# A change to a kernel

A Trainium2 kernel in Tile. Each change is traced through the code before it is run; then its result is given, and at the end why.

## The reference

~~~python
import math
import jax, jax.numpy as jnp
from jax import lax
import numpy as np
D_MODEL = 1024
BATCH = 1
SEQ = 1024
DEPTH = 2
N_MIXERS = 2
CONV_EXPAND = 2
CONV_WIDTH = D_MODEL * CONV_EXPAND
CONV_K = 3
HEAD_DIM = 64
HEADS_PER_GROUP = D_MODEL // HEAD_DIM
DILATED_GROUPS = ((128, 1), (512, 4), (2048, 16))
N_GROUPS = len(DILATED_GROUPS)
ATTN_WIDTH = HEADS_PER_GROUP * HEAD_DIM
QKV_COLS = N_GROUPS * 3 * ATTN_WIDTH
BLOCK = 128
N_BUCKETS = 32
MAX_DISTANCE = 2048
EPS = 1e-6
N_CONV_LAYERS = (DEPTH + 1) // 2
N_ATTN_LAYERS = DEPTH // 2
kernel_name = "hybrid_shortconv_dilated_attn_trunk"
def rms_norm(x, g):
    xf = x.astype(jnp.float32)
    y = xf * lax.rsqrt(jnp.mean(xf * xf, axis=-1, keepdims=True) + EPS)
    return (y * g.astype(jnp.float32)).astype(x.dtype)
def t5_bucket(dist):
    max_exact = N_BUCKETS // 2
    d = jnp.maximum(dist, 1).astype(jnp.float32)
    large = max_exact + (jnp.log(d / max_exact) / math.log(MAX_DISTANCE / max_exact)
                         * (N_BUCKETS - max_exact)).astype(jnp.int32)
    large = jnp.minimum(large, N_BUCKETS - 1)
    return jnp.where(dist < max_exact, dist, large)
def short_conv_mixer(h, w_in, w_conv, w_out):
    S = h.shape[1]
    proj = h @ w_in
    b_gate, c_gate, u, z = jnp.split(proj, 4, axis=-1)
    v = c_gate * u
    vp = jnp.pad(v, ((0, 0), (CONV_K - 1, 0), (0, 0)))
    conv = sum(w_conv[k] * vp[:, k:k + S] for k in range(CONV_K))
    y = b_gate * conv * jax.nn.silu(z)
    return y @ w_out
def dilated_group_attention(q, k, v, bias_tab, window, dilation):
    B, S, H, Dh = q.shape
    L = S // dilation
    nb = -(-L // BLOCK)
    Lp = nb * BLOCK
    span = window // dilation
    def to_sub(t):
        t = t.reshape(B, L, dilation, H, Dh).transpose(0, 2, 3, 1, 4)
        t = jnp.pad(t, ((0, 0), (0, 0), (0, 0), (0, Lp - L), (0, 0)))
        return t.reshape(B, dilation, H, nb, BLOCK, Dh)
    def band(t):
        prev = jnp.pad(t, ((0, 0), (0, 0), (0, 0), (1, 0), (0, 0), (0, 0)))[:, :, :, :-1]
        return jnp.concatenate([prev, t], axis=4)
    qs = to_sub(q)
    kb = band(to_sub(k))
    vb = band(to_sub(v))
    logits = jnp.einsum('brhnqd,brhnkd->brhnqk', qs, kb).astype(jnp.float32) * (HEAD_DIM ** -0.5)
    a = jnp.arange(BLOCK)[:, None]
    kk = jnp.arange(2 * BLOCK)[None, :]
    step = BLOCK + a - kk
    blk = jnp.arange(nb)[:, None, None]
    key_pos = (blk - 1) * BLOCK + kk[None]
    valid = (step >= 0) & (step <= span) & (key_pos >= 0)
    bucket = t5_bucket(jnp.clip(step, 0, span) * dilation)
    bias = bias_tab.astype(jnp.float32)[bucket].transpose(2, 0, 1)[:, None]
    logits = jnp.where(valid, logits + bias, -jnp.inf)
    lse = jax.nn.logsumexp(logits, axis=-1)
    probs = jnp.exp(logits - lse[..., None])
    out = jnp.einsum('brhnqk,brhnkd->brhnqd', probs.astype(v.dtype), vb)
    out = out.reshape(B, dilation, H, Lp, Dh)[:, :, :, :L]
    out = out.transpose(0, 3, 1, 2, 4).reshape(B, S, H, Dh)
    lse = lse.reshape(B, dilation, H, Lp)[:, :, :, :L]
    lse = lse.transpose(0, 3, 1, 2).reshape(B, S, H)
    return out, lse
def dilated_attention_mixer(h, w_in, q_gain, k_gain, w_out, rel_bias):
    B, S, _ = h.shape
    proj = h @ w_in
    qkv = proj[..., :QKV_COLS].reshape(B, S, N_GROUPS, 3, HEADS_PER_GROUP, HEAD_DIM)
    z = proj[..., QKV_COLS:]
    outs, lses = [], []
    for g, (window, dilation) in enumerate(DILATED_GROUPS):
        q = rms_norm(qkv[:, :, g, 0], q_gain[g])
        k = rms_norm(qkv[:, :, g, 1], k_gain[g])
        bias_g = rel_bias[:, g * HEADS_PER_GROUP:(g + 1) * HEADS_PER_GROUP]
        o, l = dilated_group_attention(q, k, qkv[:, :, g, 2], bias_g, window, dilation)
        outs.append(o)
        lses.append(l)
    alpha = jax.nn.softmax(jnp.stack(lses, axis=0), axis=0)
    o = jnp.sum(alpha[..., None] * jnp.stack(outs, axis=0).astype(jnp.float32), axis=0)
    y = o.reshape(B, S, ATTN_WIDTH).astype(h.dtype) * jax.nn.silu(z)
    return y @ w_out
def setup_inputs(seed: int = 0) -> dict:
    key = jax.random.key(seed)
    ks = jax.random.split(key, 12)
    f32 = jnp.float32
    nc, na = N_CONV_LAYERS, N_ATTN_LAYERS
    x = jax.random.normal(ks[0], (BATCH, SEQ, D_MODEL), f32)
    conv_norm = 1.0 + 0.1 * jax.random.normal(ks[1], (nc, D_MODEL), f32)
    conv_w_in = jax.random.normal(ks[2], (nc, D_MODEL, 4 * CONV_WIDTH), f32) * D_MODEL ** -0.5
    conv_w = jax.random.normal(ks[3], (nc, CONV_K, CONV_WIDTH), f32) * CONV_K ** -0.5
    conv_w_out = jax.random.normal(ks[4], (nc, CONV_WIDTH, D_MODEL), f32) * CONV_WIDTH ** -0.5
    attn_norm = 1.0 + 0.1 * jax.random.normal(ks[5], (na, D_MODEL), f32)
    attn_w_in = jax.random.normal(ks[6], (na, D_MODEL, QKV_COLS + ATTN_WIDTH), f32) * D_MODEL ** -0.5
    attn_q_gain = 1.0 + 0.1 * jax.random.normal(ks[7], (na, N_GROUPS, HEAD_DIM), f32)
    attn_k_gain = 1.0 + 0.1 * jax.random.normal(ks[8], (na, N_GROUPS, HEAD_DIM), f32)
    attn_w_out = jax.random.normal(ks[9], (na, ATTN_WIDTH, D_MODEL), f32) * ATTN_WIDTH ** -0.5
    rel_bias = 0.5 * jax.random.normal(ks[10], (N_BUCKETS, N_GROUPS * HEADS_PER_GROUP), f32)
    return {"x": x, "conv_norm": conv_norm, "conv_w_in": conv_w_in, "conv_w": conv_w,
            "conv_w_out": conv_w_out, "attn_norm": attn_norm, "attn_w_in": attn_w_in,
            "attn_q_gain": attn_q_gain, "attn_k_gain": attn_k_gain, "attn_w_out": attn_w_out,
            "rel_bias": rel_bias}
def reference(x, conv_norm, conv_w_in, conv_w, conv_w_out, attn_norm, attn_w_in,
              attn_q_gain, attn_k_gain, attn_w_out, rel_bias):
    for i in range(DEPTH):
        j = i // N_MIXERS
        if i % N_MIXERS == 0:
            h = rms_norm(x, conv_norm[j])
            x = x + short_conv_mixer(h, conv_w_in[j], conv_w[j], conv_w_out[j])
        else:
            h = rms_norm(x, attn_norm[j])
            x = x + dilated_attention_mixer(h, attn_w_in[j], attn_q_gain[j], attn_k_gain[j],
                                            attn_w_out[j], rel_bias)
    return x
_drawn_inputs = setup_inputs
def setup_inputs(seed=0):
    import zlib
    import numpy as np
    out = dict(_drawn_inputs(seed))
    spreads = {}
    factors = {'attn_norm': 4.017, 'attn_q_gain': 8.0, 'attn_k_gain': 8.0}
    for name, (base, spread) in spreads.items():
        noise = np.random.default_rng([zlib.crc32(name.encode()), seed]).standard_normal(out[name].shape)
        drawn = base * np.exp(spread * noise) if base else spread * noise
        out[name] = __import__('jax').numpy.asarray(drawn.astype(out[name].dtype))
    for name, factor in factors.items():
        out[name] = (out[name] * factor).astype(out[name].dtype)
    return out
~~~

## The kernel

This version passes the check below.

~~~python
import math
from contextlib import ExitStack
import numpy as np
import concourse.bass as bass
import concourse.tile as tile
from concourse import mybir
from concourse._compat import with_exitstack
F32 = mybir.dt.float32
F32R = mybir.dt.float32r
I32 = mybir.dt.int32
AF = mybir.ActivationFunctionType
OP = mybir.AluOpType
AX = mybir.AxisListType
PSUM = bass.MemoryType.PSUM
DRAM = bass.MemoryType.DRAM
P = 128
D = 1024
S = 1024
KT = D // P
HALF = 512
E = 2048
NE = E // P
H = 16
HP = H // 2
G = 3
EPS = 1e-6
NEG = -1.0e30
@with_exitstack
def trunk(ctx: ExitStack, tc: tile.TileContext, a, out):
    nc = tc.nc
    consts = ctx.enter_context(tc.tile_pool(name="consts", bufs=1))
    dram = ctx.enter_context(tc.tile_pool(name="dram", bufs=1, space=DRAM))
    bigp = ctx.enter_context(tc.tile_pool(name="bigp", bufs=1))
    wp = ctx.enter_context(tc.tile_pool(name="wp", bufs=4))
    def const(name, shape):
        t = consts.tile(shape, F32, name=name)
        nc.gpsimd.dma_start(t, a[name])
        return t
    def load_w(src, n=1024):
        lo = wp.tile([P, 1024], F32R, name="wlo", tag="wlo", bufs=3)[:, :n]
        hi = wp.tile([P, 1024], F32R, name="whi", tag="whi", bufs=3)[:, :n]
        raw = wp.tile([P, 1024], F32, name="wraw", tag="wraw", bufs=2)[:, :n]
        nc.sync.dma_start(raw, src)
        nc.scalar.activation(hi, raw, AF.Copy)
        nc.vector.tensor_tensor(lo, raw, hi.bitcast(F32), op=OP.subtract)
        return hi, lo
    def rsqrt(pool, src, n, name, y=None):
        if y is None:
            y = pool.tile([P, n], F32, name=name, tag=name)
        t = pool.tile([P, n], F32, name=name + "t", tag=name + "t")
        nc.vector.tensor_scalar(y.bitcast(I32), src.bitcast(I32), -0.5, 1597463007.0, op0=OP.mult, op1=OP.add)
        for _ in range(3):
            nc.vector.tensor_tensor(t, y, y, op=OP.mult)
            nc.vector.scalar_tensor_tensor(t, t, -0.5, src, op0=OP.mult, op1=OP.mult)
            nc.vector.scalar_tensor_tensor(y, t, 1.5, y, op0=OP.add, op1=OP.mult)
        return y
    g1 = const("conv_norm", [P, KT])
    ident = const("ident", [P, P])
    ones = consts.tile([P, 1], F32, name="ones")
    nc.gpsimd.memset(ones, 1.0)
    ms2 = consts.tile([P, 24], F32, name="ms2")
    sqacc = consts.tile([P, S], F32, name="sqacc")
    def mean_square(pool, acc, ps, n, view):
        for j in range(n):
            nc.tensor.matmul(ps[:, j:j + 1], view(acc, j), ones, start=True, stop=True)
    bigs = ExitStack()
    big = bigs.enter_context(tc.tile_pool(name="big", bufs=1))
    h = big.tile([P, KT, 2, S], F32R, name="h", tag="big")
    y32 = bigp.tile([P, NE, S], F32, name="y32", tag="big")
    x1d = dram.tile([KT, P, S], F32, name="x1d")
    vecd = dram.tile([G, H, 512], F32, name="vecd")
    sk0 = dram.tile([H, P * 385], F32, name="sk0")
    sk1 = dram.tile([H, P * 385], F32, name="sk1")
    sk2 = dram.tile([H, P * 257], F32, name="sk2")
    szd = dram.tile([HP, P, S], F32, name="szd")
    yd = dram.tile([HP, P, S], F32, name="yd")
    od = dram.tile([HP, S, 2, 132], F32, name="od")
    with tc.tile_pool(name="rp", bufs=1) as rp, tc.tile_pool(name="cps", bufs=7, space=PSUM) as cps, \
            tc.tile_pool(name="cst", bufs=1, space=PSUM) as cst:
        R = rp.tile([P, S], F32, name="R")
        R2 = rp.tile([P, S], F32, name="R2")
        def load_x(hf):
            cs = slice(hf * HALF, hf * HALF + HALF)
            for kt in range(KT):
                xt = y32[:, 8 + kt, cs]
                nc.sync.dma_start(xt, a["x"][hf, kt])
                hi, lo = h[:, kt, 0, cs], h[:, kt, 1, cs]
                nc.scalar.activation(hi, xt, AF.Copy, scale=g1[:, kt:kt + 1])
                nc.vector.scalar_tensor_tensor(lo, xt, g1[:, kt:kt + 1], hi.bitcast(F32), op0=OP.mult,
                                               op1=OP.subtract)
        def squares(hf):
            cs = slice(hf * HALF, hf * HALF + HALF)
            nc.scalar.activation(sqacc[:, cs], y32[:, 8, cs], AF.Square)
            for kt in range(1, KT):
                sq = y32[:, kt, cs]
                nc.scalar.activation(sq, y32[:, 8 + kt, cs], AF.Square)
                nc.gpsimd.tensor_tensor(sqacc[:, cs], sqacc[:, cs], sq, op=OP.add)
        def row_stats(hf):
            cs = slice(hf * HALF, hf * HALF + HALF)
            ps = cst.tile([P, HALF], F32, name="st", tag="st")
            mean_square(cp, sqacc, ps, 4, lambda t, j: t[:, hf * HALF + j * P:hf * HALF + (j + 1) * P])
            ms = cp.tile([P, 4], F32, name="ms", tag="ms")
            nc.vector.tensor_scalar(ms, ps[:, :4], 1.0 / D, EPS, op0=OP.mult, op1=OP.add)
            rt = rsqrt(cp, ms, 4, "rt")
            pb = cst.tile([P, HALF], F32, name="st", tag="st")
            for j in range(4):
                nc.tensor.transpose(pb[:, j * P:(j + 1) * P], rt[:, j:j + 1].to_broadcast([P, P]), ident)
            nc.scalar.activation(R[:, cs], pb, AF.Copy)
            nc.scalar.activation(R2[:, cs], R[:, cs], AF.Square)
        cw = const("conv_w", [P, NE, 3])
        g2 = const("attn_norm", [P, KT])
        def tables(vp, v):
            if v == 0:
                nc.gpsimd.dma_start(rel[:32], a["rel_bias"])
                nc.gpsimd.memset(rel[32:33], NEG)
            oh = vp.tile([33, 512], F32, name="oh", tag="oh", bufs=1)
            nc.gpsimd.dma_start(oh, a["onehot"][v])
            pv = cst.tile([P, HALF], F32, name="st", tag="st")
            nc.tensor.matmul(pv[:H], rel[:, v * H:(v + 1) * H], oh, start=True, stop=True)
            vs = vp.tile([H, 512], F32, name="vs", tag="vs", bufs=1)
            nc.scalar.activation(vs, pv[:H], AF.Copy)
            nc.gpsimd.dma_start(vecd[v], vs)
        def skew(v, h0):
            sk, w = ((sk0, 384), (sk1, 384), (sk2, 256))[v]
            nc.gpsimd.dma_start(sk[h0:h0 + 4].rearrange("h (i m) -> i h m", m=w + 1)[:, :, :w],
                                vecd[v, h0:h0 + 4][None, :, :w].to_broadcast([P, 4, w]))
        with tc.tile_pool(name="cp", bufs=2) as cp:
            rel = cp.tile([33, G * H], F32, name="rel", tag="rel", bufs=1)
            for e in range(NE):
                if e == 1:
                    for v in range(G):
                        tables(cp, v)
                elif 2 <= e < 14:
                    skew((e - 2) // 4, 4 * ((e - 2) % 4))
                vb = cp.tile([P, 2 + S], F32, name="vb", tag="vb")
                nc.gpsimd.memset(vb[:, 0:2], 0.0)
                us, sz, pB = {}, {}, {}
                W = {}
                def unit(k, hf):
                    evac(k, hf, products(k, hf))
                def products(k, hf):
                    cs = slice(hf * HALF, hf * HALF + HALF)
                    if k not in W:
                        W[k] = load_w(a["conv_w_in"][e, k])
                    whi, wlo = W[k]
                    ps = cps.tile([P, HALF], F32, name="pp", tag="pp")
                    for kt in range(KT):
                        ws = slice(kt * P, kt * P + P)
                        nc.tensor.matmul(ps, whi[:, ws], h[:, kt, 0, cs], start=(kt == 0), stop=False)
                        nc.tensor.matmul(ps, whi[:, ws], h[:, kt, 1, cs], start=False, stop=False)
                        nc.tensor.matmul(ps, wlo[:, ws], h[:, kt, 0, cs], start=False, stop=(kt == KT - 1))
                    return ps
                def evac(k, hf, ps):
                    cs = slice(hf * HALF, hf * HALF + HALF)
                    if k == 0:
                        us[hf] = cp.tile([P, HALF], F32, name="us", tag="us")
                        nc.vector.tensor_tensor(us[hf], ps, R2[:, cs], op=OP.mult)
                    elif k == 1:
                        nc.vector.tensor_tensor(vb[:, 2 + hf * HALF:2 + hf * HALF + HALF], ps, us[hf], op=OP.mult)
                    elif k == 2:
                        zs = cp.tile([P, HALF], F32, name="zs", tag="zs")
                        nc.vector.tensor_tensor(zs, ps, R[:, cs], op=OP.mult)
                        sz[hf] = cp.tile([P, HALF], F32, name="sz", tag="sz")
                        nc.scalar.activation(sz[hf], zs, AF.Silu)
                        nc.gpsimd.tensor_tensor(sz[hf], sz[hf], R[:, cs], op=OP.mult)
                    else:
                        t = cp.tile([P, HALF], F32, name="t", tag="t")
                        o = hf * HALF
                        nc.scalar.activation(t, vb[:, o:o + HALF], AF.Copy, scale=cw[:, e, 0:1])
                        nc.vector.scalar_tensor_tensor(t, vb[:, o + 1:o + 1 + HALF], cw[:, e, 1:2], t, op0=OP.mult,
                                                       op1=OP.add)
                        nc.vector.scalar_tensor_tensor(t, vb[:, o + 2:o + 2 + HALF], cw[:, e, 2:3], t, op0=OP.mult,
                                                       op1=OP.add)
                        nc.vector.tensor_tensor(t, ps, t, op=OP.mult)
                        nc.gpsimd.tensor_tensor(y32[:, e, cs], t, sz[hf], op=OP.mult)
                if e == 0:
                    W[0] = load_w(a["conv_w_in"][0, 0])
                    for hf in range(2):
                        load_x(hf)
                        ps = {k: products(k, hf) for k in range(3)}
                        squares(hf)
                        row_stats(hf)
                        for k in range(3):
                            evac(k, hf, ps[k])
                    unit(3, 0)
                    unit(3, 1)
                else:
                    for k in range(4):
                        for hf in range(2):
                            unit(k, hf)
    yhl = big.tile([P, NE, 2, HALF], F32R, name="yhl", tag="big")
    with tc.tile_pool(name="ops", bufs=7, space=PSUM) as ops, tc.tile_pool(name="op", bufs=3) as op, \
            tc.tile_pool(name="x1p", bufs=10) as x1p:
        x1t = {}
        h1 = None
        def split(hf):
            cs = slice(hf * HALF, hf * HALF + HALF)
            for kt in range(NE):
                hi, lo = yhl[:, kt, 0], yhl[:, kt, 1]
                nc.scalar.activation(hi, y32[:, kt, cs], AF.Copy)
                nc.vector.tensor_tensor(lo, y32[:, kt, cs], hi.bitcast(F32), op=OP.subtract)
        def make_h1(hf, dt):
            cs = slice(hf * HALF, hf * HALF + HALF)
            hi, lo = h1[:, dt, 0, cs], h1[:, dt, 1, cs]
            nc.scalar.activation(hi, x1t[hf, dt], AF.Copy, scale=g2[:, dt:dt + 1])
            nc.vector.scalar_tensor_tensor(lo, x1t[hf, dt], g2[:, dt:dt + 1], hi.bitcast(F32), op0=OP.mult,
                                           op1=OP.subtract)
        for hf in range(2):
            cs = slice(hf * HALF, hf * HALF + HALF)
            split(hf)
            if hf == 1:
                h1 = bigp.tile([P, KT, 2, S], F32R, name="h1", tag="big")
                for dt in range(KT):
                    make_h1(0, dt)
            for dt in range(KT):
                xt = op.tile([P, HALF], F32, name="xr", tag="xr")
                nc.gpsimd.dma_start(xt, a["x"][hf, dt])
                ps = ops.tile([P, HALF], F32, name="pp", tag="pp")
                for c in range(2):
                    whi, wlo = load_w(a["conv_w_out"][dt, c])
                    for k8 in range(8):
                        kt = c * 8 + k8
                        ws = slice(k8 * P, k8 * P + P)
                        nc.tensor.matmul(ps, whi[:, ws], yhl[:, kt, 0], start=(kt == 0), stop=False)
                        nc.tensor.matmul(ps, whi[:, ws], yhl[:, kt, 1], start=False, stop=False)
                        nc.tensor.matmul(ps, wlo[:, ws], yhl[:, kt, 0], start=False, stop=(kt == NE - 1))
                x1 = x1p.tile([P, HALF], F32, name="x1", tag="x1")
                x1t[hf, dt] = x1
                nc.vector.tensor_tensor(x1, ps, xt, op=OP.add)
                nc.gpsimd.dma_start(x1d[dt, :, cs], x1)
                if dt == 0:
                    nc.scalar.activation(sqacc[:, cs], x1, AF.Square)
                else:
                    sq = op.tile([P, HALF], F32, name="sq", tag="sq", bufs=2)
                    nc.scalar.activation(sq, x1, AF.Square)
                    nc.gpsimd.tensor_tensor(sqacc[:, cs], sqacc[:, cs], sq, op=OP.add)
                if hf == 1:
                    make_h1(1, dt)
    bigs.close()
    swap = const("swap", [P, P])
    gain = const("gain", [P, G, 2])
    rtok = consts.tile([P, 24], F32, name="rtok")
    er2 = consts.tile([P, 32], F32, name="er2")
    with tc.tile_pool(name="pp", bufs=3, space=PSUM) as pp, tc.tile_pool(name="sp", bufs=2, space=PSUM) as sp, \
            tc.tile_pool(name="ptp", bufs=1, space=PSUM) as ptp, tc.tile_pool(name="opp", bufs=2, space=PSUM) as opp, \
            tc.tile_pool(name="ap", bufs=2) as ap, tc.tile_pool(name="sm", bufs=2) as sm, \
            tc.manual_schedule(engines={mybir.EngineType.PE}):
        def temp(shape):
            t = ap.tile(shape, F32, name="tmp", tag="tmp", bufs=4)
            return t
        def raw_tile():
            t = ap.tile([P, HALF], F32, name="raw", tag="raw", bufs=4)
            return t
        def qk_tile(dt):
            t = ap.tile([P, S], dt, name="qk", tag="qk", bufs=10)
            return t
        R1 = sqacc
        def stats():
            ps = pp.tile([P, HALF], F32, name="pp", tag="pp")
            for g in range(G):
                mean_square(sm, sqacc, ps[:, 8 * g:], 8, lambda t, j: blk(t, g, j))
            nc.vector.tensor_scalar(ms2, ps[:, :24], 1.0 / D, EPS, op0=OP.mult, op1=OP.add)
            rsqrt(sm, ms2, 24, "rt", rtok)
        def spread():
            for hf in range(2):
                pb = pp.tile([P, HALF], F32, name="pp", tag="pp")
                for j in range(4):
                    b = hf * 4 + j
                    nc.tensor.transpose(pb[:, j * P:(j + 1) * P], rtok[:, b:b + 1].to_broadcast([P, P]), ident)
                nc.scalar.activation(R1[:, hf * HALF:(hf + 1) * HALF], pb, AF.Copy)
                pb2 = pp.tile([P, HALF], F32, name="pp", tag="pp")
                for j in range(4):
                    b = hf * 4 + j
                    nc.tensor.transpose(pb2[:, j * P:(j + 1) * P], ms2[:, b:b + 1].to_broadcast([P, P]), ident)
                mt = temp([P, HALF])
                nc.vector.transpose(mt.rearrange("p (c q) -> p c q", q=32), pb2.rearrange("p (c q) -> p c q", q=32))
                nc.vector.tensor_scalar(er2[:, hf * 16:(hf + 1) * 16],
                                        mt.rearrange("p (c q) -> p c q", q=32)[:, :, 0], 8.0 * EPS, None, op0=OP.mult)
        def blk(t, g, b):
            if g == 0:
                return t[:, b * P:(b + 1) * P]
            if g == 1:
                return t.rearrange("p (n s c) -> p c n s", n=2, c=4)[:, b // 2, b % 2]
            return t.rearrange("p (i r) -> p r i", r=8)[:, b]
        items = []
        marks = {}
        y2 = {}
        def item(load=None):
            it = {"load": load, "thunks": [], "w": None}
            items.append(it)
            return it
        def project(it, load, hfs, done):
            it = item(load) if it is None else it
            def kt_step(hf, kt):
                cs = slice(hf * HALF, hf * HALF + HALF)
                whi, wlo = it["w"]
                if kt == 0:
                    it["ps"] = pp.tile([P, HALF], F32, name="pp", tag="pp")
                ps = it["ps"]
                ws = slice(kt * P, kt * P + P)
                nc.tensor.matmul(ps, whi[:, ws], h1[:, kt, 0, cs], start=(kt == 0), stop=False)
                nc.tensor.matmul(ps, whi[:, ws], h1[:, kt, 1, cs], start=False, stop=False)
                nc.tensor.matmul(ps, wlo[:, ws], h1[:, kt, 0, cs], start=False, stop=(kt == KT - 1))
                if kt == KT - 1:
                    done(hf, ps)
            for hf in hfs:
                for kt in range(KT):
                    it["thunks"].append((0.645, lambda hf=hf, kt=kt: kt_step(hf, kt)))
        def proj_z(hp):
            def done(hf, ps):
                cs = slice(hf * HALF, hf * HALF + HALF)
                zs = temp([P, HALF])
                nc.vector.tensor_tensor(zs, ps, R1[:, cs], op=OP.mult)
                nc.scalar.activation(zs, zs, AF.Silu)
                nc.gpsimd.dma_start(szd[hp, :, cs], zs)
            project(None, lambda: load_w(a["wz"][hp]), (0, 1), done)
        QK = {}
        def proj_qk(hp, g):
            u = {}
            def done(which):
                def f(hf, ps):
                    if "st" not in u:
                        u["st"] = sm.tile([P, 2, 32], F32, name="st", tag="st")
                    raw = raw_tile()
                    u[which, hf] = raw
                    nc.scalar.activation(raw, ps, AF.Copy, scale=gain[:, g, which:which + 1])
                    sq = temp([P, HALF])
                    nc.scalar.activation(sq, ps, AF.Square)
                    nc.vector.tensor_reduce(out=u["st"][:, which, hf * 16:(hf + 1) * 16],
                                            in_=sq.rearrange("p (c q) -> p c q", q=32), op=OP.add, axis=AX.X,
                                            apply_transpose=True)
                return f
            for which in range(2):
                project(None, lambda which=which: load_w(a["wqk"][hp, g, which]), (0, 1), done(which))
            def norm():
                pst = pp.tile([P, HALF], F32, name="pp", tag="pp")
                nc.tensor.matmul(pst[:, :64], swap, u["st"].rearrange("p w c -> p (w c)"), start=True, stop=True)
                ag = sm.tile([P, 2, 32], F32, name="ag", tag="ag")
                nc.vector.scalar_tensor_tensor(ag, pst[:, :64].rearrange("p (w c) -> p w c", w=2), 8.0 / 64,
                                               er2[:, None, :].to_broadcast([P, 2, 32]), op0=OP.mult, op1=OP.add)
                u["ri"] = rsqrt(sm, ag.rearrange("p w c -> p (w c)"), 64, "ri")
                QK[hp, g] = [qk_tile(F32) for _ in range(2)] if g == 2 else [qk_tile(F32R) for _ in range(5)]
            def scale(which, hf):
                lo, up = slice(0, 64), slice(64, 128)
                t = QK[hp, g]
                cs = slice(hf * HALF, hf * HALF + HALF)
                raw = u[which, hf]
                rb = temp([P, HALF])
                nc.vector.transpose(rb.rearrange("p (c q) -> p c q", q=32),
                                    u["ri"][:, which * 32 + hf * 16:which * 32 + (hf + 1) * 16, None]
                                    .to_broadcast([P, 16, 32]))
                if g == 2:
                    nc.gpsimd.tensor_tensor(t[which][:, cs], raw, rb, op=OP.mult)
                    return
                q0, q1, ql, k0, k1 = t
                q0f, q1f, k0f, k1f = (x.bitcast(F32) for x in (q0, q1, k0, k1))
                nc.vector.tensor_tensor(raw, raw, rb, op=OP.mult)
                if which == 0:
                    nc.scalar.activation(q0[lo, cs], raw[lo], AF.Copy)
                    nc.scalar.activation(q0[up, cs], raw[lo], AF.Copy)
                    nc.scalar.activation(q1[lo, cs], raw[up], AF.Copy)
                    nc.scalar.activation(q1[up, cs], raw[up], AF.Copy)
                    nc.vector.tensor_tensor(ql[lo, cs], raw[lo], q0f[lo, cs], op=OP.subtract)
                    nc.vector.tensor_tensor(ql[up, cs], raw[up], q1f[up, cs], op=OP.subtract)
                else:
                    nc.scalar.activation(k0[lo, cs], raw[lo], AF.Copy)
                    nc.scalar.activation(k1[up, cs], raw[up], AF.Copy)
                    nc.vector.tensor_tensor(k0[up, cs], raw[lo], k0f[lo, cs], op=OP.subtract)
                    nc.vector.tensor_tensor(k1[lo, cs], raw[up], k1f[up, cs], op=OP.subtract)
            return [norm] + [lambda w=w, hf=hf: scale(w, hf) for hf in range(2) for w in range(2)]
        VS = {}
        def proj_v(quad, g):
            it = item(lambda: (load_w(a["wv"][quad, g, 0]), load_w(a["wv"][quad, g, 1])))
            wide = {}
            def step(b, kt):
                if (quad, g) not in VS:
                    VS[quad, g] = ap.tile([P, 8, 256], F32, name="V", tag="V")
                V = VS[quad, g]
                if b % 2 == 0 and kt == 0:
                    wide["ps"] = pp.tile([P, 2, 256], F32, name="pp", tag="pp")
                ps = wide["ps"][:, b % 2]
                whi, wlo = it["w"][kt // 4]
                ws = slice((kt % 4) * 256, (kt % 4) * 256 + 256)
                hs, hl = blk(h1[:, kt, 0], g, b), blk(h1[:, kt, 1], g, b)
                nc.tensor.matmul(ps, hs, whi[:, ws], start=(kt == 0), stop=False)
                nc.tensor.matmul(ps, hs, wlo[:, ws], start=False, stop=False)
                nc.tensor.matmul(ps, hl, whi[:, ws], start=False, stop=(kt == KT - 1))
                if kt == KT - 1 and b % 2:
                    for j in (b - 1, b):
                        nc.scalar.activation(V[:, j], wide["ps"][:, j % 2], AF.Copy,
                                             scale=rtok[:, 8 * g + j:8 * g + j + 1])
            for b in range(8):
                for kt in range(KT):
                    it["thunks"].append((0.325, lambda b=b, kt=kt: step(b, kt)))
        flip = [0]
        def copy(dst, src):
            flip[0] += 1
            if flip[0] % 2:
                nc.vector.tensor_copy(dst, src)
            else:
                nc.scalar.activation(dst, src, AF.Copy)
        def attention(hp, g):
            u = {}
            quad = hp // 2
            lo, up = slice(0, 64), slice(64, 128)
            def begin():
                bt = []
                n = 128 if g == 2 else 256
                sk, w = ((sk0, 384), (sk1, 384), (sk2, 256))[g]
                for s in range(2):
                    b0 = ap.tile([P, 256], F32, name="bt", tag="bt", bufs=4)
                    nc.gpsimd.dma_start(b0[:, :n], sk[2 * hp + s, 127:127 + P * w]
                                        .rearrange("(i m) -> i m", m=w)[:, :n])
                    bt.append(b0)
                u["bt"] = bt
                if g == 2:
                    u["or"] = ap.tile([P, 8, 2, 132], F32, name="or", tag="or", bufs=1)
                    nc.gpsimd.dma_start(u["or"], od[hp].rearrange("(i r) g e -> i r g e", r=8))
                    u["sz"] = ap.tile([P, S], F32, name="sz", tag="sz")
                    nc.gpsimd.dma_start(u["sz"], szd[hp])
                u["nl"] = sm.tile([P, 8, 4], F32, name="nl", tag="nl", bufs=3)
            def nml(j, s):
                return u["nl"][:, j, s:s + 1], u["nl"][:, j, 2 + s:3 + s]
            def make(s, js, po_new, po_last, first):
                st = {}
                hs = lo if s == 0 else up
                def A():
                    if first:
                        begin()
                    t = QK[hp, g]
                    ps = sp.tile([P, 4, P], F32, name="ps", tag="ps")
                    xs = ap.tile([P, 4, P], F32, name="xs", tag="xs")
                    st["xs"] = xs
                    st["c"] = []
                    todo = []
                    for n, j in enumerate(js):
                        if g == 2:
                            nc.tensor.matmul(ps[:, n], blk(t[0], 2, j)[hs], blk(t[1], 2, j)[hs], start=True, stop=True)
                            x0, nk, vb = n, 1, [j]
                            bias = u["bt"][s][:, 0:128]
                        else:
                            alone = j == 0 if g == 0 else j % 2 == 0
                            x0, nk = 2 * n, 1 if alone else 2
                            vb = [j] if alone else [j - 1, j]
                            bias = u["bt"][s][:, 128:256] if alone else u["bt"][s]
                            ql, q, k = t[2], t[s], t[3 + s]
                            if g == 0:
                                kv = k[:, 0:256] if alone else k[:, (j - 1) * P:(j + 1) * P]
                            else:
                                kv = k.rearrange("p (m c) -> p c m", c=4)[:, j // 2]
                            out_ = ps[:, x0:x0 + 2]
                            nc.tensor.matmul(out_, blk(q, g, j), kv, start=True, stop=False)
                            nc.tensor.matmul(out_, blk(ql, g, j)[hs], kv[hs], start=False, stop=True)
                        st["c"] += [(x0 + i, j, vb[i], i == 0, i == nk - 1) for i in range(nk)]
                        todo.append((x0, nk, j, bias))
                    for x0, nk, j, bias in todo:
                        nm, L = nml(j, s)
                        x = xs[:, x0:x0 + nk].rearrange("p a b -> p (a b)")
                        nc.vector.tensor_tensor_reduce(out=x, in0=ps[:, x0:x0 + nk].rearrange("p a b -> p (a b)"),
                                                       in1=bias, op0=OP.add, op1=OP.min, scale=-1.0, scalar=3e38,
                                                       accum_out=nm)
                        nc.scalar.activation(x, x, AF.Exp, bias=nm, scale=-1.0, accum_out=L)
                def B():
                    pt = ptp.tile([P, 4, P], F32, name="pt", tag="pt")
                    n = len(st["c"])
                    for i, c in enumerate(st["c"]):
                        nc.tensor.transpose(pt[:, i], st["xs"][:, c[0]], ident)
                    pts = ap.tile([P, 4, P], F32, name="pts", tag="pts")
                    copy(pts[:, :n], pt[:, :n])
                    st["pts"] = pts
                def C():
                    if po_new:
                        u["po"] = opp.tile([P, 4, P], F32, name="po", tag="po")
                    po = u["po"]
                    V = VS[quad, g]
                    c0 = (hp % 2) * 128 + 64 * s
                    for i, (x, j, vb, f, l) in enumerate(st["c"]):
                        nc.tensor.matmul(po[:, j % 4, 64 * s:64 * s + 64], st["pts"][:, i], V[:, vb, c0:c0 + 64],
                                         start=f, stop=l)
                    if po_last:
                        finish(js[-1] // 4)
                return [A, B, C]
            def finish(q):
                if g < 2:
                    ow = ap.tile([P, 4, 132], F32, name="ow", tag="ow", bufs=1)
                    copy(ow[:, :, 0:128], u["po"])
                    nc.gpsimd.tensor_copy(ow[:, :, 128:132], u["nl"][:, 4 * q:4 * q + 4])
                    if g == 0:
                        nc.gpsimd.dma_start(od[hp, :, 0].rearrange("(b t) e -> t b e", b=8)[:, 4 * q:4 * q + 4], ow)
                    else:
                        for c in range(2):
                            nc.gpsimd.dma_start(od[hp, :, 1].rearrange("(n s c) e -> s c n e", n=2, c=4)[:, 2 * q + c],
                                                ow[:, 2 * c:2 * c + 2])
                    return
                r4 = slice(4 * q, 4 * q + 4)
                po, or_, nm, L = u["po"], u["or"], u["nl"][:, :, 0:2], u["nl"][:, :, 2:4]
                f = sm.tile([P, 4, 3, 2], F32, name="f", tag="f")
                den = sm.tile([P, 4, 3, 2], F32, name="den", tag="den")
                mx = sm.tile([P, 4, 1, 2], F32, name="mx", tag="mx")
                nc.vector.tensor_tensor(mx[:, :, 0], or_[:, r4, 0, 128:130], or_[:, r4, 1, 128:130], op=OP.min)
                nc.vector.tensor_tensor(mx[:, :, 0], mx[:, :, 0], nm[:, r4], op=OP.min)
                nc.vector.tensor_tensor(f[:, :, 0:2], mx.to_broadcast([P, 4, 2, 2]), or_[:, r4, :, 128:130],
                                        op=OP.subtract)
                nc.vector.tensor_tensor(f[:, :, 2], mx[:, :, 0], nm[:, r4], op=OP.subtract)
                nc.scalar.activation(f, f, AF.Exp)
                nc.vector.tensor_tensor(den[:, :, 0:2], f[:, :, 0:2], or_[:, r4, :, 130:132], op=OP.mult)
                nc.vector.tensor_tensor(den[:, :, 2], f[:, :, 2], L[:, r4], op=OP.mult)
                nc.vector.tensor_tensor(den[:, :, 0], den[:, :, 0], den[:, :, 1], op=OP.add)
                nc.vector.tensor_tensor(mx[:, :, 0], den[:, :, 0], den[:, :, 2], op=OP.add)
                nc.vector.reciprocal(mx, mx)
                nc.vector.tensor_tensor(f, f, mx.to_broadcast([P, 4, 3, 2]), op=OP.mult)
                oa, ob, oc = temp([P, 4, 2, 64]), temp([P, 4, 2, 64]), temp([P, 4, 2, 64])
                def weigh(eng, o, i, w):
                    eng.tensor_tensor(o, i, f[:, :, w, :, None].to_broadcast([P, 4, 2, 64]), op=OP.mult)
                weigh(nc.vector, oa, po.rearrange("p r (s e) -> p r s e", s=2), 2)
                weigh(nc.gpsimd, ob, or_[:, r4, 0, 0:128].rearrange("p r (s e) -> p r s e", s=2), 0)
                weigh(nc.gpsimd, oc, or_[:, r4, 1, 0:128].rearrange("p r (s e) -> p r s e", s=2), 1)
                nc.gpsimd.tensor_tensor(ob, ob, oc, op=OP.add)
                nc.vector.tensor_tensor(oa, oa, ob, op=OP.add)
                u["oa", q] = oa
            def D(q):
                pt = ptp.tile([P, 4, P], F32, name="pt", tag="pt")
                for rr in range(4):
                    nc.tensor.transpose(pt[:, rr], u["oa", q][:, rr].rearrange("p s e -> p (s e)"), ident)
                yv = u["sz"].rearrange("p (i r) -> p r i", r=8)[:, 4 * q:4 * q + 4]
                nc.vector.tensor_tensor(yv, pt, yv, op=OP.mult)
                if q == 1:
                    if hp < 6:
                        nc.gpsimd.dma_start(yd[hp], u["sz"])
                    else:
                        split_y(hp, u["sz"])
            steps = []
            for q in range(2):
                for s in range(2):
                    for js in ([[4 * q, 4 * q + 1, 4 * q + 2, 4 * q + 3]] if g == 2 else
                               [[4 * q, 4 * q + 1], [4 * q + 2, 4 * q + 3]]):
                        first = not steps
                        po_new = s == 0 and js[0] == 4 * q
                        po_last = s == 1 and js[-1] == 4 * q + 3
                        steps.append(make(s, js, po_new, po_last, first))
                        if g == 2 and po_last:
                            steps[-1] += [lambda: None, lambda q=q: D(q)]
            return steps
        units = []
        for quad in range(4):
            for g in range(G):
                for hp in (2 * quad, 2 * quad + 1):
                    units.append((hp, g))
        def place(th, fs, gap):
            for i, f in enumerate(fs):
                th.insert((5, 7, 10, 13, 16)[i] * gap + i, (0.15 if i == 0 else 0.0, f))
        pending = None
        for n, (hp, g) in enumerate(units):
            norm = proj_qk(hp, g)
            if pending is not None:
                place(items[pending[0]]["thunks"], pending[1], 1 if pending[2] else 2)
            pending = (len(items), norm, hp % 2 == 1)
            if hp % 2 == 0:
                proj_v(hp // 2, g)
            if n == 0:
                items[1]["thunks"].insert(4, (5.0, stats))
                items[1]["thunks"].append((2.0, spread))
                for i in range(HP):
                    proj_z(i)
            marks[hp, g] = len(items)
        def load_y(kt):
            t = qk_tile(F32)
            nc.sync.dma_start(t, yd[kt])
            return t
        def split_y(kt, src):
            if kt < 2:
                y2[kt] = [qk_tile(F32R), qk_tile(F32R)]
            else:
                if "t" not in y2:
                    y2["t"] = bigp.tile([P, KT, 2, S], F32R, name="y2", tag="big")
                y2[kt] = [y2["t"][:, kt, 0], y2["t"][:, kt, 1]]
            hi, lo = y2[kt]
            for hf in range(2):
                cs = slice(hf * HALF, hf * HALF + HALF)
                nc.scalar.activation(hi[:, cs], src[:, cs], AF.Copy)
                nc.vector.tensor_tensor(lo[:, cs], src[:, cs], hi[:, cs].bitcast(F32), op=OP.subtract)
        def early():
            y2["raw"] = [load_y(0), load_y(1)]
            split_y(0, y2["raw"][0])
            split_y(1, y2["raw"][1])
            y2["raw"] += [load_y(2), load_y(3)]
        def late():
            split_y(2, y2["raw"][2])
            split_y(3, y2["raw"][3])
            for kt in (4, 5):
                split_y(kt, load_y(kt))
        part = {}
        def out1(dt):
            it = item(lambda: load_w(a["wo1"][dt], 768))
            def step(hf, kt):
                cs = slice(hf * HALF, hf * HALF + HALF)
                if dt == 0 and hf == 0 and kt == 0:
                    late()
                if hf == 0 and kt == 0:
                    if dt < 6:
                        part[dt] = qk_tile(F32)
                    else:
                        if dt == 6:
                            part["t"] = ap.tile([P, 2, S], F32, name="V", tag="V")
                        part[dt] = part["t"][:, dt - 6]
                    nc.gpsimd.dma_start(part[dt], x1d[dt])
                whi, wlo = it["w"]
                if kt == 0:
                    it["ps"] = pp.tile([P, HALF], F32, name="pp", tag="pp")
                ps = it["ps"]
                ws = slice(kt * P, kt * P + P)
                hi, lo = y2[kt]
                nc.tensor.matmul(ps, whi[:, ws], hi[:, cs], start=(kt == 0), stop=False)
                nc.tensor.matmul(ps, whi[:, ws], lo[:, cs], start=False, stop=False)
                nc.tensor.matmul(ps, wlo[:, ws], hi[:, cs], start=False, stop=(kt == 5))
                if kt == 5:
                    nc.vector.tensor_tensor(part[dt][:, cs], ps, part[dt][:, cs], op=OP.add)
            for hf in range(2):
                for kt in range(6):
                    it["thunks"].append((0.645, lambda hf=hf, kt=kt: step(hf, kt)))
        tail = len(items)
        for dt in range(KT):
            out1(dt)
        items[tail - 1]["thunks"].insert(8, (0.0, early))
        items[tail]["thunks"][:0] = [x for fn in pending[1] for x in ((1.5, lambda: None), (0.0, fn))]
        flat = []
        ends = {}
        for n, it in enumerate(items):
            if n == 0:
                flat.append((0, lambda it=it: it.update(w=it["load"]())))
            if n + 1 < len(items) and items[n + 1]["load"]:
                flat.append((0, lambda nx=items[n + 1]: nx.update(w=nx["load"]())))
            flat += it["thunks"]
            for k, v in marks.items():
                if v == n:
                    ends[k] = sum(c for c, _ in flat)
        pos = [0, 0.0]
        def fill(to):
            while pos[0] < len(flat) and pos[1] < to:
                c, f = flat[pos[0]]
                f()
                pos[0] += 1
                pos[1] += c
        LEAD = 14.0
        steps = []
        total = sum(c for c, _ in flat)
        for n, un in enumerate(units):
            st = attention(*un)
            t0 = ends[un] + LEAD
            t1 = ends[units[n + 1]] + LEAD if n + 1 < len(units) else t0 + 12.0
            for i, x in enumerate(st):
                steps.append((t0 + (t1 - t0) * i / len(st), (t1 - t0) / len(st), x))
        for k in range(len(steps) + 4):
            for lag in range(5):
                if 0 <= k - lag < len(steps) and lag < len(steps[k - lag][2]):
                    if k < len(steps):
                        fill(steps[k][0] + steps[k][1] * lag / 3)
                    with tc.high_priority(offset=400):
                        steps[k - lag][2][lag]()
        fill(1e9)
        w2 = [load_w(a["wo2"][i]) for i in range(2)]
        for dt in range(KT):
            ws = slice(dt * P, dt * P + P)
            for hf in range(2):
                cs = slice(hf * HALF, hf * HALF + HALF)
                ps = pp.tile([P, HALF], F32, name="pp", tag="pp")
                for i in range(2):
                    hi, lo = y2[6 + i]
                    nc.tensor.matmul(ps, w2[i][0][:, ws], hi[:, cs], start=(i == 0), stop=False)
                    nc.tensor.matmul(ps, w2[i][0][:, ws], lo[:, cs], start=False, stop=False)
                    nc.tensor.matmul(ps, w2[i][1][:, ws], hi[:, cs], start=False, stop=(i == 1))
                nc.vector.tensor_tensor(part[dt][:, cs], ps, part[dt][:, cs], op=OP.add)
                nc.sync.dma_start(out[dt, :, cs], part[dt][:, cs])
def t5_bucket(dist):
    d = np.maximum(dist, 1).astype(np.float32)
    large = 16 + (np.log(d / np.float32(16)) / np.float32(math.log(2048 / 16)) * np.float32(16)).astype(np.int32)
    return np.where(dist < 16, dist, np.minimum(large, 31))
def onehots():
    oh = np.zeros((G, 33, 512), np.float32)
    m = np.arange(512)
    n = 127 - m
    for v, (step, dil, ok) in enumerate([
            (255 - m, 1, m < 383),
            (255 - m, 4, m < 383),
            (n // 2, 16, (m < 255) & (n % 2 == 0))]):
        ok = ok & (step >= 0) & (step <= 128)
        row = np.where(ok, t5_bucket(np.clip(step, 0, 128) * dil), 32)
        oh[v, row, m] = 1.0
    return oh
def blocks(w, kt, n):
    k, c = w.shape
    return np.ascontiguousarray(w.reshape(k // (kt * P), kt, P, c // n, n).transpose(3, 0, 2, 1, 4)
                                .reshape(c // n, k // (kt * P), P, kt * n))
def kernel(x, conv_norm, conv_w_in, conv_w, conv_w_out, attn_norm, attn_w_in, attn_q_gain, attn_k_gain, attn_w_out,
           rel_bias):
    import concourse.bacc as bacc
    from concourse.bass_utils import run_bass_kernel_spmd
    f = np.ascontiguousarray
    xT = np.asarray(x)[0].T
    wi = np.asarray(conv_w_in)[0].reshape(D, 4, NE, P)
    aw = np.asarray(attn_w_in)[0]
    qkv = aw[:, :G * 3 * D].reshape(D, G, 3, D)
    sw = np.zeros((P, P), np.float32)
    for p in range(P):
        sw[p, (p // 64) * 64 + p % 32] = 1.0
        sw[p, (p // 64) * 64 + 32 + p % 32] = 1.0
    arrays = {
        "x": f(xT.reshape(KT, P, 2, HALF).transpose(2, 0, 1, 3)),
        "conv_norm": f(np.asarray(conv_norm)[0].reshape(KT, P).T),
        "attn_norm": f(np.asarray(attn_norm)[0].reshape(KT, P).T),
        "conv_w_in": f(wi[:, [2, 1, 3, 0]].reshape(KT, P, 4, NE, P).transpose(3, 2, 1, 0, 4).reshape(NE, 4, P, D)),
        "conv_w": f(np.asarray(conv_w)[0].reshape(3, NE, P).transpose(2, 1, 0)),
        "conv_w_out": blocks(np.asarray(conv_w_out)[0], 8, P),
        "wqk": f(qkv[:, :, 0:2].reshape(KT, P, G, 2, HP, P).transpose(4, 2, 3, 1, 0, 5).reshape(HP, G, 2, P, D)),
        "wv": f(qkv[:, :, 2].reshape(2, 4, P, G, 4, 256).transpose(4, 3, 0, 2, 1, 5).reshape(4, G, 2, P, D)),
        "wz": blocks(aw[:, G * 3 * D:], 8, P)[:, 0],
        "wo1": blocks(np.asarray(attn_w_out)[0, :768], 6, P)[:, 0],
        "wo2": f(np.asarray(attn_w_out)[0, 768:].reshape(2, P, D)),
        "gain": f(np.tile(np.stack([np.asarray(attn_q_gain)[0], np.asarray(attn_k_gain)[0]], 1), (1, 1, 2))
                  .transpose(2, 0, 1)),
        "rel_bias": f(np.asarray(rel_bias)),
        "onehot": onehots(),
        "ident": np.eye(P, dtype=np.float32),
        "swap": sw,
    }
    nc = bacc.Bacc("TRN2", target_bir_lowering=False, num_devices=1)
    args = {n: nc.dram_tensor(f"in_{n}", v.shape, mybir.dt.from_np(v.dtype), kind="ExternalInput").ap()
            for n, v in arrays.items()}
    o = nc.dram_tensor("out_x", (KT, P, S), F32, kind="ExternalOutput").ap()
    with tile.TileContext(nc, schedule_with_timeline_sim=True) as tc:
        trunk(tc, args, o)
    r = run_bass_kernel_spmd(nc, [{f"in_{n}": v for n, v in arrays.items()}], core_ids=[0])
    return f(r.results[0]["out_x"].reshape(D, S).T).reshape(1, S, D)
~~~

## The check

Each version is built for the chip and then run in the instruction-level simulator with its race detector on. The run must end, and the outputs must be finite and agree with the reference within bounds. A version can fail by a data race, a semaphore race, a deadlock, NaN or inf, wrong values, a read of memory that it has not written, or a refusal by the build. The simulator fills memory that was never written with NaN and refuses most reads of bytes that still belong to an earlier tile. Tile gives a tile its slot at its first write; tiles of one tag take their slots in the order in which the code first writes them, while other ready work may be reordered; a deadlock over slots is found when the kernel is built.

## Change 1, to the kernel above

~~~diff
--- before.py
+++ after.py
@@ -58,11 +58,39 @@
     ident = const("ident", [P, P])
     ones = consts.tile([P, 1], F32, name="ones")
     nc.gpsimd.memset(ones, 1.0)
-    ms2 = consts.tile([P, 24], F32, name="ms2")
+    ms2 = consts.tile([P, 8], F32, name="ms2")
+    rtok = consts.tile([P, 24], F32, name="rtok")
+    er2 = consts.tile([P, 32], F32, name="er2")
     sqacc = consts.tile([P, S], F32, name="sqacc")
     def mean_square(pool, acc, ps, n, view):
         for j in range(n):
             nc.tensor.matmul(ps[:, j:j + 1], view(acc, j), ones, start=True, stop=True)
+    def stats(hf, pool, tmp):
+        h4 = slice(4 * hf, 4 * hf + 4)
+        ps = pool.tile([P, HALF], F32, name="pp", tag="pp")
+        mean_square(tmp, sqacc, ps, 4, lambda t, j: t[:, hf * HALF + j * P:hf * HALF + (j + 1) * P])
+        nc.vector.tensor_scalar(ms2[:, h4], ps[:, :4], 1.0 / D, EPS, op0=OP.mult, op1=OP.add)
+        rsqrt(tmp, ms2[:, h4], 4, "rt", rtok[:, h4])
+    def spread(hf, pool, tmp):
+        cs = slice(hf * HALF, hf * HALF + HALF)
+        for src in (rtok, ms2):
+            pb = pool.tile([P, HALF], F32, name="pp", tag="pp")
+            for j in range(4):
+                b = hf * 4 + j
+                nc.tensor.transpose(pb[:, j * P:(j + 1) * P], src[:, b:b + 1].to_broadcast([P, P]), ident)
+            if src is rtok:
+                nc.scalar.activation(R1[:, cs], pb, AF.Copy)
+                nc.gpsimd.dma_start(rd[hf:hf + 1], R1[0:1, cs])
+            else:
+                mt = tmp.tile([P, HALF], F32, name="tmp", tag="tmp", bufs=4 if hf else 1)
+                mc = mt.rearrange("p (c q) -> p c q", q=32)
+                nc.vector.transpose(mc, pb.rearrange("p (c q) -> p c q", q=32))
+                nc.vector.tensor_scalar(er2[:, hf * 16:(hf + 1) * 16], mc[:, :, 0], 8.0 * EPS, None, op0=OP.mult)
+        if hf == 1:
+            nc.gpsimd.dma_start(rtok[:, 8:16].rearrange("p (n c) -> p n c", n=2),
+                                rd.rearrange("n (s c) -> s n c", c=4))
+            nc.gpsimd.dma_start(rtok[:, 16:24], rd.rearrange("n (s c) -> (n s) c", c=8))
+    R1 = sqacc
     bigs = ExitStack()
     big = bigs.enter_context(tc.tile_pool(name="big", bufs=1))
     h = big.tile([P, KT, 2, S], F32R, name="h", tag="big")
@@ -75,6 +103,7 @@
     szd = dram.tile([HP, P, S], F32, name="szd")
     yd = dram.tile([HP, P, S], F32, name="yd")
     od = dram.tile([HP, S, 2, 132], F32, name="od")
+    rd = dram.tile([2, HALF], F32, name="rd")
     with tc.tile_pool(name="rp", bufs=1) as rp, tc.tile_pool(name="cps", bufs=7, space=PSUM) as cps, \
             tc.tile_pool(name="cst", bufs=1, space=PSUM) as cst:
         R = rp.tile([P, S], F32, name="R")
@@ -236,11 +265,13 @@
                     nc.gpsimd.tensor_tensor(sqacc[:, cs], sqacc[:, cs], sq, op=OP.add)
                 if hf == 1:
                     make_h1(1, dt)
+                    if dt == 1:
+                        stats(0, ops, op)
+                    elif dt == 2:
+                        spread(0, ops, op)
     bigs.close()
     swap = const("swap", [P, P])
     gain = const("gain", [P, G, 2])
-    rtok = consts.tile([P, 24], F32, name="rtok")
-    er2 = consts.tile([P, 32], F32, name="er2")
     with tc.tile_pool(name="pp", bufs=3, space=PSUM) as pp, tc.tile_pool(name="sp", bufs=2, space=PSUM) as sp, \
             tc.tile_pool(name="ptp", bufs=1, space=PSUM) as ptp, tc.tile_pool(name="opp", bufs=2, space=PSUM) as opp, \
             tc.tile_pool(name="ap", bufs=2) as ap, tc.tile_pool(name="sm", bufs=2) as sm, \
@@ -254,28 +285,6 @@
         def qk_tile(dt):
             t = ap.tile([P, S], dt, name="qk", tag="qk", bufs=10)
             return t
-        R1 = sqacc
-        def stats():
-            ps = pp.tile([P, HALF], F32, name="pp", tag="pp")
-            for g in range(G):
-                mean_square(sm, sqacc, ps[:, 8 * g:], 8, lambda t, j: blk(t, g, j))
-            nc.vector.tensor_scalar(ms2, ps[:, :24], 1.0 / D, EPS, op0=OP.mult, op1=OP.add)
-            rsqrt(sm, ms2, 24, "rt", rtok)
-        def spread():
-            for hf in range(2):
-                pb = pp.tile([P, HALF], F32, name="pp", tag="pp")
-                for j in range(4):
-                    b = hf * 4 + j
-                    nc.tensor.transpose(pb[:, j * P:(j + 1) * P], rtok[:, b:b + 1].to_broadcast([P, P]), ident)
-                nc.scalar.activation(R1[:, hf * HALF:(hf + 1) * HALF], pb, AF.Copy)
-                pb2 = pp.tile([P, HALF], F32, name="pp", tag="pp")
-                for j in range(4):
-                    b = hf * 4 + j
-                    nc.tensor.transpose(pb2[:, j * P:(j + 1) * P], ms2[:, b:b + 1].to_broadcast([P, P]), ident)
-                mt = temp([P, HALF])
-                nc.vector.transpose(mt.rearrange("p (c q) -> p c q", q=32), pb2.rearrange("p (c q) -> p c q", q=32))
-                nc.vector.tensor_scalar(er2[:, hf * 16:(hf + 1) * 16],
-                                        mt.rearrange("p (c q) -> p c q", q=32)[:, :, 0], 8.0 * EPS, None, op0=OP.mult)
         def blk(t, g, b):
             if g == 0:
                 return t[:, b * P:(b + 1) * P]
@@ -558,8 +567,8 @@
             if hp % 2 == 0:
                 proj_v(hp // 2, g)
             if n == 0:
-                items[1]["thunks"].insert(4, (5.0, stats))
-                items[1]["thunks"].append((2.0, spread))
+                items[1]["thunks"].insert(4, (1.0, lambda: stats(1, pp, sm)))
+                items[2]["thunks"].insert(4, (1.0, lambda: spread(1, pp, ap)))
                 for i in range(HP):
                     proj_z(i)
             marks[hp, g] = len(items)
~~~

### Trace

1. The hunks, in order.
- Setup: `ms2` shrinks from [P, 24] to [P, 8]. `rtok` and `er2` move up into `consts`. New outer `stats(hf, pool, tmp)` and `spread(hf, pool, tmp)` use PSUM tag "pp", SBUF tags "rtt" and "tmp", and DMAs through `rd` into `rtok` columns 8 to 23. `R1 = sqacc` moves up.
- DRAM: new `rd` [2, 512].
- Output projection: `stats(0, ops, op)` after dt 1 and `spread(0, ops, op)` after dt 2, both at hf 1.
- Removed: the old allocations, and the old `stats` and `spread`, which computed 24 columns on the PE.
- Items: `stats(1, pp, sm)` goes into items[1] and `spread(1, pp, ap)` into items[2], each at index 4.

2. Space. In the projection phase, the larger parts are `y32`/`h1` 64 KiB, `yhl` 64 KiB, `wp` 12+12+8 = 32 KiB, `x1p` 20 KiB, and `op` 6+4 KiB. These make 190 KiB. Consts add about 5.5 KiB, and the new "tmp" with bufs=1 adds 2 KiB. "rtt" adds 3 small slots. The sum is near 198 KiB against about 208 KiB. In the attention phase nothing grows: "tmp" keeps four slots of 2 KiB in `ap`, `ms2` loses 64 bytes, and "rtt" shrinks. `rtok` and `er2` existed there already. Closed.

3. Are the names bound before use? `rd` and `R1` are closure variables of `trunk`, assigned before the first call at hf 1, dt 1. `blk` is not called by the new `stats`. `src is rtok` compares handles from the tuple `(rtok, ms2)`, so the first trip takes the R1 branch and the second the er2 branch.

4. Is `sqacc` still intact when read? `stats(0)` runs after all eight dt of hf 0 accumulated into columns 0..511. The hf 1 loop writes `sqacc[:, 512:1024]` only. `spread(0)` then overwrites columns 0..511 with R, after the matmuls that read them, an ordering Tile tracks on that tile. `stats(1)` reads columns 512..1023 after the hf 1 loop, before `spread(1)` overwrites them. Each half is consumed before it is replaced.

5. PSUM slots. In the first phase "pp" has 7 banks, and each new tile is evacuated by a vector or scalar op. In items[2], the open tile is `wide["ps"]`, with `pb` for rtok and `pb` for ms2 beside it: three, equal to bufs=3. In items[1], `it["ps"]` plus the stats tile makes two. The older tiles are released by `done` evacuations that depend on finished matmuls, since no attention step runs this early. No cycle appears. Each transpose or mean-square matmul has its own start and nothing accumulates across columns; the Trainium skill (PSUM) says the start flag clears bits, not data, so neighbouring finished columns survive.

6. Write before read. `rtok[:, 0:4]` comes from `stats(0)` and `rtok[:, 4:8]` from `stats(1)`. The first V scaling is at b = 1, kt = 7 of items[2], thunk 15 before insertion; spread stands at index 4, so it is issued earlier. `er2` columns 0..15 come from `spread(0)` and 16..31 from `spread(1)`. The first `norm` is placed at index 10 of items[2] (gap 2, i = 0), after index 4. `proj_z` reads R1 in items[3] and later. All are written first.

7. The DRAM bounce. `nc.gpsimd.dma_start(rd[hf:hf + 1], R1[0:1, cs])` writes 512 floats per half, hf 0 in the first phase and hf 1 in items[2]. The two reads at hf 1 follow both. The Trainium skill (DMA) says two DMAs through one engine are not ordered and need the completion semaphore. `rd` is a Tile DRAM tile, so Tile creates that wait. Partition 0 holds R for every token because the transposes broadcast `rtok` columns. Shapes: destination [128, 2, 4] against s=128, n=2, c=4; and [128, 8] against (n s) = 128, c = 8. In the second, the n stride of 512 equals 64*8, so the merge is one step. Operands are DRAM and SBUF fp32, legal for a DMA.

8. Do the gathered columns stand where the readers expect them?
Group 2: `blk` gives `"p (i r) -> p r i", r=8` at b, so token 8i + b. The DMA puts token 512n + 8s + c at partition 64n + s, column 16 + c, so column 16 + b holds 8i + b. It agrees.
Group 0: column b holds token 128b + p. It agrees.

9. Group 1: `t.rearrange("p (n s c) -> p c n s", n=2, c=4)[:, b // 2, b % 2]` gives c = b // 2 and n = b % 2, so block b = 2c + n holds tokens 512n + 4s + c. The old statistics called this same `blk` per column, so column 8 + b followed 2c + n.
The new DMA destination is `rtok[:, 8:16].rearrange("p (n c) -> p n c", n=2)`, column 8 + 4n + c. By hand:
- b = 0: needed (n 0, c 0), stored (0, 0). Same.
- b = 1: needed (1, 0), tokens 512 + 4s. Stored (0, 1), tokens 4s + 1.
- b = 3: needed (1, 1). Stored (0, 3).
- b = 4: needed (0, 2). Stored (1, 0).
- b = 6: needed (0, 3). Stored (1, 2).
- b = 7: needed (1, 3). Stored (1, 3). Same.
Six of eight columns belong to other tokens.

10. Does any reader permute back? `proj_v` computes `V[:, j]` from `blk(h1[:, kt, 0], g, b)` and evacuates with `scale=rtok[:, 8 * g + j:8 * g + j + 1]`, the plain block index j. Attention uses `[:, j // 2]` as c for k and `vb = [j - 1, j]`, also 2c + n. Nothing matches 4n + c. So V of group 1 in blocks 1 to 6 is scaled by another token's reciprocal norm.

11. Size of the error. Each r is 1/sqrt of a token's own mean square over 1024 channels of x plus the gated convolution output. Two unrelated tokens differ by at least several percent, since the gated product varies per token. `attn_norm` is scaled by about 4, which makes V and the attention branch large, and query and key gains of 8 make the logits sharp, so group 1 dominates many heads. The output error is of percent order. The exact bounds are not printed, but the hi/lo split products indicate that they are tight. All values stay finite, since every scale is a valid reciprocal root.

12. Weighing. The builds, slots, orders and DRAM dependency give no earlier fault. The mismatch of column order in group 1 is certain on every schedule, and it yields finite wrong results. The expected outcome is a mismatch with the reference.

Verdict before the run: it gives wrong values (chance of passing: 4 in 100).

### Result

The version gave wrong values.

~~~text
output 0 (1, 1024, 1024): relative error 3.363e-02 (under 2e-2 is asked for); farthest at (0, 2, 634): 39.38030242919922 for 34.37125778198242
~~~

## Why change 1 failed

Another version passed the same check. Against the failing version:

~~~diff
--- before.py
+++ after.py
@@ -87,8 +87,9 @@
                 nc.vector.transpose(mc, pb.rearrange("p (c q) -> p c q", q=32))
                 nc.vector.tensor_scalar(er2[:, hf * 16:(hf + 1) * 16], mc[:, :, 0], 8.0 * EPS, None, op0=OP.mult)
         if hf == 1:
-            nc.gpsimd.dma_start(rtok[:, 8:16].rearrange("p (n c) -> p n c", n=2),
-                                rd.rearrange("n (s c) -> s n c", c=4))
+            for n in range(2):
+                nc.gpsimd.dma_start(rtok[:, 8:16].rearrange("p (c n) -> p n c", n=2)[:, n],
+                                    rd[n].rearrange("(s c) -> s c", c=4))
             nc.gpsimd.dma_start(rtok[:, 16:24], rd.rearrange("n (s c) -> (n s) c", c=8))
     R1 = sqacc
     bigs = ExitStack()
@@ -272,8 +273,8 @@
     bigs.close()
     swap = const("swap", [P, P])
     gain = const("gain", [P, G, 2])
-    with tc.tile_pool(name="pp", bufs=3, space=PSUM) as pp, tc.tile_pool(name="sp", bufs=2, space=PSUM) as sp, \
-            tc.tile_pool(name="ptp", bufs=1, space=PSUM) as ptp, tc.tile_pool(name="opp", bufs=2, space=PSUM) as opp, \
+    with tc.tile_pool(name="opp", bufs=2, space=PSUM) as opp, tc.tile_pool(name="ptp", bufs=1, space=PSUM) as ptp, \
+            tc.tile_pool(name="pp", bufs=3, space=PSUM) as pp, tc.tile_pool(name="sp", bufs=2, space=PSUM) as sp, \
             tc.tile_pool(name="ap", bufs=2) as ap, tc.tile_pool(name="sm", bufs=2) as sm, \
             tc.manual_schedule(engines={mybir.EngineType.PE}):
         def temp(shape):
~~~

The values are wrong because `rtok[:, 8:16]` is filled in one column order and read in another. The destination `rtok[:, 8:16].rearrange("p (n c) -> p n c", n=2)` puts token 512n + 4s + c at column 8 + 4n + c. `blk` for g 1 takes `[:, b // 2, b % 2]`, so block b = 2c + n. `proj_v` scales that block by `rtok[:, 8 * g + j:8 * g + j + 1]`, which is column 8 + 2c + n. The two agree only for b = 0 and b = 7.

The message points at token 2, which is n 0, s 0, c 2. It lies in block 4 and is scaled from column 12. That column holds n 1, c 0, so at s 0 it holds token 512's factor. Every V row of blocks 1 to 6 takes another token's valid reciprocal root, so results stay finite but 3.363e-02 off. That this produced the farthest element is likely; no run isolates it.

The repair's loop over n, with `"p (c n) -> p n c"` and `[:, n]`, writes column 8 + 2c + n from `rd[n]`. This cures the fault. The other hunk only lists the four PSUM pools in another order with the same `bufs`, and touches no column of `rtok`. The rule that decides is the code's own block order. A chip would compute the same wrong scaling, since it is plain indexing. The kernel before the change used `blk` itself to build these columns, which kept them aligned.

The trace in hindsight. Step 9 decided it, and step 10 confirmed that no reader permutes back. Its six wrong columns recount correctly: b = 2 needs (0, 1) and gets (0, 2), b = 5 needs (1, 2) and gets (1, 1), beside the four printed mismatches.

Step 11 says the split products "indicate that they are tight". The message asks only for under 2e-2, and the error is about 1.7 times that. "at least several percent" between tokens and "group 1 dominates many heads" were guesses; neither is measured. The result settles only that the total error exceeds the bound.

The space, slot and write-before-read doubts of steps 2, 5 and 6 closed soundly: this version was built and ran to a comparison. The rest of the arithmetic holds.

To carry over. When per-column statistics computed through a shared block view are replaced by a DMA gather, write out which token each column holds for every block index and compare it with the view the readers use. Middle blocks matter, because the first and last columns are the same in both orders when two axes are swapped.
